# Moving two output gates and one merge gate ahead of the Strassen projections, projecting all value groups with `quad_tok`, and rescaling the side-work schedule

A Trainium2 kernel in Tile, reviewed for correctness before it was run.

## The reference

~~~python
import jax
import jax.numpy as jnp
from jax import lax
import numpy as np
D_MODEL = 2048
BATCH = 1
SEQ = 256
DEPTH = 1
GRID_W = 64
CTX_LEN = 256
EPS = 1e-6
ATT_HEADS = 16
ATT_KV_HEADS = 4
ATT_GROUP = ATT_HEADS // ATT_KV_HEADS
ATT_HEAD_DIM = 128
ATT_WIDTH = ATT_HEADS * ATT_HEAD_DIM
ATT_KV_WIDTH = ATT_KV_HEADS * ATT_HEAD_DIM
WINDOW = 128
Q_BLOCK = 128
ROPE_BASE = 10000.0
HG_HEADS = 16
HG_EXPAND = 128
HG_HEAD_V = 128
HG_FDIM = HG_HEADS * HG_EXPAND
HG_VDIM = HG_HEADS * HG_HEAD_V
CHUNK = 64
LB_REST_INIT = 1.5
N_BRANCH = 2
OFF_ATT_Q = 0
OFF_ATT_K = OFF_ATT_Q + ATT_WIDTH
OFF_ATT_V = OFF_ATT_K + ATT_KV_WIDTH
OFF_ATT_G = OFF_ATT_V + ATT_KV_WIDTH
OFF_HG_Q = OFF_ATT_G + ATT_WIDTH
OFF_HG_FF = OFF_HG_Q + HG_FDIM
OFF_HG_FB = OFF_HG_FF + HG_FDIM
OFF_HG_I = OFF_HG_FB + HG_FDIM
OFF_HG_G = OFF_HG_I + HG_VDIM
OFF_MERGE = OFF_HG_G + HG_VDIM
IN_COLS = OFF_MERGE + N_BRANCH * D_MODEL
kernel_name = 'hybrid_hgrn2_swa_sink_block'
def rmsnorm(x, gain):
    xf = x.astype(jnp.float32)
    y = xf * lax.rsqrt(jnp.mean(xf * xf, axis=-1, keepdims=True) + EPS)
    return (y * gain.astype(jnp.float32)).astype(x.dtype)
def split_columns(p):
    return (p[..., OFF_ATT_Q:OFF_ATT_K], p[..., OFF_ATT_K:OFF_ATT_V], p[..., OFF_ATT_V:OFF_ATT_G],
            p[..., OFF_ATT_G:OFF_HG_Q], p[..., OFF_HG_Q:OFF_HG_FF], p[..., OFF_HG_FF:OFF_HG_FB],
            p[..., OFF_HG_FB:OFF_HG_I], p[..., OFF_HG_I:OFF_HG_G], p[..., OFF_HG_G:OFF_MERGE],
            p[..., OFF_MERGE:OFF_MERGE + D_MODEL], p[..., OFF_MERGE + D_MODEL:IN_COLS])
def axial_rope_tables(rows, dtype):
    row = jnp.repeat(jnp.arange(rows, dtype=jnp.float32), GRID_W)
    col = jnp.tile(jnp.arange(GRID_W, dtype=jnp.float32), rows)
    half = ATT_HEAD_DIM // 2
    inv_freq = 1.0 / (ROPE_BASE ** (jnp.arange(0, half, 2, dtype=jnp.float32) / half))
    ang_r = row[:, None] * inv_freq[None, :]
    ang_c = col[:, None] * inv_freq[None, :]
    ang = jnp.concatenate([ang_r, ang_r, ang_c, ang_c], axis=-1)
    return jnp.cos(ang).astype(dtype), jnp.sin(ang).astype(dtype)
def apply_axial_rope(x, cos, sin):
    x1, x2, x3, x4 = jnp.split(x, 4, axis=-1)
    rot = jnp.concatenate([-x2, x1, -x4, x3], axis=-1)
    return x * cos[:, None, :] + rot * sin[:, None, :]
def sink_softmax_av(s, v, sink):
    sk = sink.astype(jnp.float32).reshape(ATT_KV_HEADS, ATT_GROUP)[None, :, :, None]
    m = jnp.maximum(jnp.max(s, axis=-1), sk)
    p = jnp.exp(s - m[..., None])
    den = jnp.sum(p, axis=-1) + jnp.exp(sk - m)
    p = (p / den[..., None]).astype(v.dtype)
    return jnp.einsum('bkgqn,bnkd->bqkgd', p, v)
def window_attention(q, k, v, k_ctx, v_ctx, sink):
    B, n = q.shape[0], q.shape[1]
    nb = n // Q_BLOCK
    span = Q_BLOCK + 2 * WINDOW
    qb = q.reshape(B, nb, Q_BLOCK, ATT_KV_HEADS, ATT_GROUP, ATT_HEAD_DIM).transpose(1, 0, 2, 3, 4, 5)
    pad = ((0, 0), (WINDOW, WINDOW), (0, 0), (0, 0))
    kp = jnp.pad(k, pad)
    vp = jnp.pad(v, pad)
    def block(args):
        qn, start = args
        kb = lax.dynamic_slice_in_dim(kp, start, span, axis=1)
        vb = lax.dynamic_slice_in_dim(vp, start, span, axis=1)
        qi = start + jnp.arange(Q_BLOCK)
        kj = start - WINDOW + jnp.arange(span)
        valid = (jnp.abs(qi[:, None] - kj[None, :]) <= WINDOW) & (kj >= 0)[None, :] & (kj < n)[None, :]
        s_lat = jnp.einsum('bqkgd,bskd->bkgqs', qn, kb).astype(jnp.float32)
        s_lat = jnp.where(valid, s_lat, -jnp.inf)
        s_ctx = jnp.einsum('bqkgd,bskd->bkgqs', qn, k_ctx).astype(jnp.float32)
        s = jnp.concatenate([s_lat, s_ctx], axis=-1)
        return sink_softmax_av(s, jnp.concatenate([vb, v_ctx], axis=1), sink)
    out = lax.map(block, (qb, jnp.arange(nb) * Q_BLOCK))
    return out.transpose(1, 0, 2, 3, 4, 5).reshape(B, n, ATT_WIDTH)
def context_attention(q_c, k_c, v_c, sink):
    B, L = q_c.shape[0], q_c.shape[1]
    qg = q_c.reshape(B, L, ATT_KV_HEADS, ATT_GROUP, ATT_HEAD_DIM)
    s = jnp.einsum('bqkgd,bskd->bkgqs', qg, k_c).astype(jnp.float32)
    return sink_softmax_av(s, v_c, sink).reshape(B, L, ATT_WIDTH)
def to_heads(a):
    B, T, _ = a.shape
    return a.reshape(B, T, HG_HEADS, -1).transpose(0, 2, 1, 3)
def hgrn_forget(z, lb):
    lbf = lb[None, None, :]
    f = lbf + (1.0 - lbf) * jax.nn.sigmoid(z.astype(jnp.float32))
    return to_heads(jnp.log(f)), to_heads(1.0 - f)
def hgrn2_scan(q, k, v, logf, s0):
    B, H, T, dk = q.shape
    dv = v.shape[-1]
    nc = T // CHUNK
    def chunks(a):
        return jnp.moveaxis(a.astype(jnp.float32).reshape(B, H, nc, CHUNK, a.shape[-1]), 2, 0)
    causal = jnp.tril(jnp.ones((CHUNK, CHUNK), dtype=bool))
    def step(S, inp):
        qc, kc, vc, gc = inp
        G = jnp.cumsum(gc, axis=2)
        G_end = G[:, :, -1:, :]
        o_inter = jnp.einsum('bhtk,bhkv->bhtv', qc * jnp.exp(G), S)
        diff = G[:, :, :, None, :] - G[:, :, None, :, :]
        decay = jnp.exp(jnp.where(causal[:, :, None], diff, -jnp.inf))
        A = jnp.einsum('bhtk,bhsk,bhtsk->bhts', qc, kc, decay)
        o = o_inter + jnp.einsum('bhts,bhsv->bhtv', A, vc)
        S_new = jnp.exp(G_end[:, :, 0, :, None]) * S + jnp.einsum('bhsk,bhsv->bhkv', kc * jnp.exp(G_end - G), vc)
        return S_new, o
    s_end, o = lax.scan(step, s0.astype(jnp.float32), (chunks(q), chunks(k), chunks(v), chunks(logf)))
    o = jnp.moveaxis(o, 0, 2).reshape(B, H, T, dv)
    return o, s_end
def hgrn2_final_state(k, v, logf):
    G = jnp.cumsum(logf, axis=2)
    w = k.astype(jnp.float32) * jnp.exp(G[:, :, -1:, :] - G)
    return jnp.einsum('bhsk,bhsv->bhkv', w, v.astype(jnp.float32))
def flip_t(a):
    return jnp.flip(a, axis=2)
def hgrn2_bidir(q, v, k_f, g_f, k_b, g_b, s_f, s_b):
    o_f, s_f_end = hgrn2_scan(q, k_f, v, g_f, s_f)
    o_b, s_b_end = hgrn2_scan(flip_t(q), flip_t(k_b), flip_t(v), flip_t(g_b), s_b)
    return o_f + flip_t(o_b), s_f_end, s_b_end
def hgrn_readout(o, gain, gate):
    B, H, T, dv = o.shape
    on = rmsnorm(o.transpose(0, 2, 1, 3), gain.reshape(H, dv)).reshape(B, T, H * dv)
    return on.astype(gate.dtype) * jax.nn.silu(gate)
def merge_and_project(att_branch, hg_branch, m_a, m_b, b_m, w_o_hgrn_l, w_o_attn_l, w_out_l):
    y_a = hg_branch @ w_o_hgrn_l
    y_b = att_branch @ w_o_attn_l
    y = jax.nn.sigmoid(m_a + b_m[0]) * y_a + jax.nn.sigmoid(m_b + b_m[1]) * y_b
    return y @ w_out_l
def setup_inputs(seed: int = 0) -> dict:
    key = jax.random.key(seed)
    ks = jax.random.split(key, 17)
    f32 = jnp.float32
    nrm = lambda k, shape: jax.random.normal(k, shape, dtype=f32)
    return {
        'x': nrm(ks[0], (BATCH, SEQ, D_MODEL)),
        'c': nrm(ks[1], (BATCH, D_MODEL)),
        'ctx': nrm(ks[2], (BATCH, CTX_LEN, D_MODEL)),
        'c_ctx': nrm(ks[3], (D_MODEL,)),
        'w_ada': nrm(ks[4], (DEPTH, D_MODEL, 3 * D_MODEL)) * (0.5 * D_MODEL ** -0.5),
        'b_ada': nrm(ks[5], (DEPTH, 3 * D_MODEL)) * 0.02,
        'norm_gain': 1.0 + 0.02 * nrm(ks[6], (DEPTH, D_MODEL)),
        'w_in': nrm(ks[7], (DEPTH, D_MODEL, IN_COLS)) * D_MODEL ** -0.5,
        'b_merge': nrm(ks[8], (DEPTH, N_BRANCH, D_MODEL)) * 0.02,
        'lb_logits_fwd': (0.1 * nrm(ks[9], (DEPTH + 1, HG_FDIM))).at[-1].add(LB_REST_INIT),
        'lb_logits_bwd': (0.1 * nrm(ks[10], (DEPTH + 1, HG_FDIM))).at[-1].add(LB_REST_INIT),
        'hgrn_norm_gain': 1.0 + 0.02 * nrm(ks[11], (DEPTH, HG_VDIM)),
        'w_o_hgrn': nrm(ks[12], (DEPTH, HG_VDIM, D_MODEL)) * HG_VDIM ** -0.5,
        'sink_logits': nrm(ks[13], (DEPTH, ATT_HEADS)) * 0.5,
        'w_o_attn': nrm(ks[14], (DEPTH, ATT_WIDTH, D_MODEL)) * ATT_WIDTH ** -0.5,
        'w_out': nrm(ks[15], (DEPTH, D_MODEL, D_MODEL)) * D_MODEL ** -0.5,
        'final_norm_gain': 1.0 + 0.02 * nrm(ks[16], (D_MODEL,)),
    }
def reference(x, c, ctx, c_ctx, w_ada, b_ada, norm_gain, w_in, b_merge, lb_logits_fwd, lb_logits_bwd,
              hgrn_norm_gain, w_o_hgrn, sink_logits, w_o_attn, w_out, final_norm_gain):
    B, n, _ = x.shape
    L = ctx.shape[1]
    rows = n // GRID_W
    cos, sin = axial_rope_tables(rows, x.dtype)
    q_scale = ATT_HEAD_DIM ** -0.5
    lb_f_all = jnp.cumsum(jax.nn.softmax(lb_logits_fwd.astype(jnp.float32), axis=0), axis=0)
    lb_b_all = jnp.cumsum(jax.nn.softmax(lb_logits_bwd.astype(jnp.float32), axis=0), axis=0)
    h, hc = x, ctx
    for l in range(DEPTH):
        last = l == DEPTH - 1
        mod = jax.nn.silu(c) @ w_ada[l] + b_ada[l]
        shift, scale, gate = jnp.split(mod[:, None, :], 3, axis=-1)
        mod_c = jax.nn.silu(c_ctx) @ w_ada[l] + b_ada[l]
        shift_c, scale_c, gate_c = jnp.split(mod_c, 3, axis=-1)
        xn = rmsnorm(h, norm_gain[l]) * (1.0 + scale) + shift
        cn = rmsnorm(hc, norm_gain[l]) * (1.0 + scale_c) + shift_c
        aq, ak, av, ag, hq, hff, hfb, hi, hg, ma, mb = split_columns(xn @ w_in[l])
        caq, cak, cav, cag, chq, chff, chfb, chi, chg, cma, cmb = split_columns(cn @ w_in[l])
        q = apply_axial_rope(aq.reshape(B, n, ATT_HEADS, ATT_HEAD_DIM), cos, sin) * q_scale
        k = apply_axial_rope(ak.reshape(B, n, ATT_KV_HEADS, ATT_HEAD_DIM), cos, sin)
        v = av.reshape(B, n, ATT_KV_HEADS, ATT_HEAD_DIM)
        k_c = cak.reshape(B, L, ATT_KV_HEADS, ATT_HEAD_DIM)
        v_c = cav.reshape(B, L, ATT_KV_HEADS, ATT_HEAD_DIM)
        att_branch = window_attention(q, k, v, k_c, v_c, sink_logits[l]) * jax.nn.silu(ag)
        g_f, k_f = hgrn_forget(hff, lb_f_all[l])
        g_b, k_b = hgrn_forget(hfb, lb_b_all[l])
        cg_f, ck_f = hgrn_forget(chff, lb_f_all[l])
        cg_b, ck_b = hgrn_forget(chfb, lb_b_all[l])
        v_h = to_heads(hi)
        cv_h = to_heads(chi)
        q_h = to_heads(jax.nn.silu(hq))
        if last:
            s_f = hgrn2_final_state(ck_f, cv_h, cg_f)
            s_b = hgrn2_final_state(flip_t(ck_b), flip_t(cv_h), flip_t(cg_b))
        else:
            cq_h = to_heads(jax.nn.silu(chq))
            zero = jnp.zeros((B, HG_HEADS, HG_EXPAND, HG_HEAD_V), jnp.float32)
            co, s_f, s_b = hgrn2_bidir(cq_h, cv_h, ck_f, cg_f, ck_b, cg_b, zero, zero)
            c_att = context_attention(caq.reshape(B, L, ATT_HEADS, ATT_HEAD_DIM) * q_scale, k_c, v_c,
                                      sink_logits[l]) * jax.nn.silu(cag)
            c_hg = hgrn_readout(co, hgrn_norm_gain[l], chg)
            hc = hc + gate_c * merge_and_project(c_att, c_hg, cma, cmb, b_merge[l],
                                                 w_o_hgrn[l], w_o_attn[l], w_out[l])
        o, _, _ = hgrn2_bidir(q_h, v_h, k_f, g_f, k_b, g_b, s_f, s_b)
        hg_branch = hgrn_readout(o, hgrn_norm_gain[l], hg)
        h = h + gate * merge_and_project(att_branch, hg_branch, ma, mb, b_merge[l],
                                         w_o_hgrn[l], w_o_attn[l], w_out[l])
    return rmsnorm(h, final_norm_gain)
_drawn_inputs = setup_inputs
def setup_inputs(seed=0):
    import zlib
    import numpy as np
    out = dict(_drawn_inputs(seed))
    spreads = {}
    factors = {'ctx': 6.502,
     'c_ctx': 3.121,
     'b_ada': 5.965,
     'norm_gain': 8.0,
     'b_merge': 21.596,
     'lb_logits_fwd': 2.936,
     'lb_logits_bwd': 2.984,
     'hgrn_norm_gain': 39.943,
     'sink_logits': 8.0,
     'final_norm_gain': 8.418}
    for name, (base, spread) in spreads.items():
        noise = np.random.default_rng([zlib.crc32(name.encode()), seed]).standard_normal(out[name].shape)
        drawn = base * np.exp(spread * noise) if base else spread * noise
        out[name] = jnp.asarray(drawn.astype(out[name].dtype))
    for name, factor in factors.items():
        out[name] = (out[name] * factor).astype(out[name].dtype)
    return out
~~~

## The kernel before

This version produced NaN or inf:

~~~text
NonfiniteError: ag3_146 has 65536 nan elements, 50%
~~~

Parts that the change does not touch are left out, as marked.

~~~python
from contextlib import ExitStack
import concourse.bass as bass
import concourse.tile as tile
from concourse import mybir
from concourse._compat import with_exitstack
F32 = mybir.dt.float32
F32R = mybir.dt.float32r
U8 = mybir.dt.uint8
AF = mybir.ActivationFunctionType
ALU = mybir.AluOpType
PSUM = bass.MemoryType.PSUM
P = 128
D = 2048
T = 256
KT = D // P
HD = 128
EPS = 1e-6
NEG = -3.0e38
PRIO = 100000
C_Q, C_K, C_V, C_G = 0, 2048, 2560, 3072
C_HQ, C_FF, C_FB, C_HI, C_HG = 5120, 7168, 9216, 11264, 13312
C_MA, C_MB = 15360, 17408
K_ID = 0
K_COS = 128
K_SIN = K_COS + 2 * HD
K_TRI = K_SIN + 2 * HD
K_END = K_TRI + 2 * P
LEVELS = (1, 2, 4, 8, 16)
@with_exitstack
def block_kernel(ctx: ExitStack, tc: tile.TileContext, x, c, cx, c_ctx, w_ada, b_ada, norm_gain, w_in,
# ... lines 31 to 33 left out
    def pl(name, bufs=1, **kw):
        return tc.tile_pool(name=name, bufs=bufs, **kw)
# ... lines 36 to 42 left out
    dram = ctx.enter_context(pl("dram", space=bass.MemoryType.DRAM))
    def row_bcast(src, n):
        return bass.AP(src.tensor, src.offset, [[0, P], [1, n]])
    def wload(w, row0, nk, col0, ncol, rp=None):
        raw = (rp or wp).tile([P, 1024], F32, tag="raw", name="raw", bufs=8 if rp else 5)
# ... lines 48 to 57 left out
    def wchunk(w, row0, nk, col0, ncol):
        cl = col0 if isinstance(col0, tuple) else (col0,)
        raw, rv = wload(w, row0, nk, cl, ncol)
        h = wp.tile([P, 1024], F32R, tag="wh", name="wh", bufs=3)
        lo = wp.tile([P, 1024], F32R, tag="wl", name="wl", bufs=3)
# ... lines 63 to 79 left out
    def bank(name="pj"):
        return pj.tile([P, 512], F32, tag="pj", name=name)
    def proj_tok_g(w, col0, src, toks):
        banks = [bank() for _ in toks]
        for k0 in range(0, KT, 2):
# ... lines 85 to 89 left out
    def result(g):
        while True:
            try:
                next(g)
            except StopIteration as e:
                return e.value
    def proj_tok(*a):
        return result(proj_tok_g(*a))
    def proj_col_chunk(banks, ch, k0, ntok, nk=4, j0=0):
# ... lines 99 to 123 left out
    def halves_sum(bank_, tag, bufs):
        o = base.tile([P, 512], F32, tag=tag, name="hsum", bufs=bufs)
# ... lines 126 to 128 left out
    cs = few.tile([P, K_END], F32, name="cs")
    ident = cs[:, K_ID: K_ID + P]
    mk = pad.tile([P, len(LEVELS), 32], U8, name="mk")
    crow = pad.tile([48, P], F32, name="crow")
    pad.tile([P, 88], F32, name="space0")
    mhalf = pad.tile([P, 8], F32, name="mhalf")
    pool.memset(mhalf, -0.5)
    xHL = base.tile([P, 2, KT, 512], F32R, tag="xHL", name="xHL")
    xH, xL = xHL[:, 0], xHL[:, 1]
    cols = pad.tile([P, P], F32, name="cols")
    lbc = pad.tile([P, 4, 16], F32, name="lbc")
# ... lines 140 to 143 left out
    def rstd_of(ss, n, rs):
        w = ss.shape[1]
        pool.tensor_scalar(rs, ss, 1.0 / n, EPS, op0=ALU.mult, op1=ALU.add)
        pool.tensor_tensor(rs, rs, mhalf[:, :w], op=ALU.pow)
    def x_st(kt, t):
        sl = slice(t * P, (t + 1) * P)
        return xH[:, kt, sl], xL[:, kt, sl]
# ... lines 151 to 156 left out
    def gate_end(acc, g):
        tq = ps.tile([P, 512], F32, tag="o" if g == 2 else "tp", name="tqg")
        for q in range(4):
            pe.transpose(tq[:, q * P: (q + 1) * P], acc[:, q * P: (q + 1) * P], ident)
        red = pad.tile([P, 4], F32, tag="redg", name="redg")
# ... lines 162 to 164 left out
    def forget(banks, d, h0, F):
        for i in range(2):
            sg = base.tile([P, 512], F32, tag="sm", name="sg", bufs=3)
# ... lines 168 to 170 left out
    cg = pad.tile([P, KT], F32, name="cg")
    gcol = few.tile([P, KT], F32, name="gcol")
    few.tile([P, 16], F32, name="space1")
    gate_rows = dram.tile([KT, P], F32, name="gate_rows")
    F_dr = [[dram.tile([P, 1024], F32, name=f"F{d}_{n}") for n in range(8)] for d in range(2)]
    v_dr = [[dram.tile([P, 1024], F32, name=f"v{g}_{t}") for t in range(2)] for g in range(4)]
    hg_dr = [dram.tile([P, 1024], F32, name=f"hg{g}") for g in range(4)]
    ma_dr = [dram.tile([P, 1024], F32, name=f"ma{n}") for n in range(4)]
    mb_dr = [dram.tile([P, 1024], F32, name=f"mb{n}") for n in range(4)]
    kv_dr = [[dram.tile([P, 1024], F32, name=f"kv{i}_{t}") for t in range(2)] for i in range(2)]
    qr_dr = [dram.tile([P, 1024], F32, name=f"qr{j}") for j in range(4)]
    q_dr = [[dram.tile([P, 1024], F32, name=f"q{j}_{z}") for z in range(2)] for j in range(4)]
    ag_dr = [dram.tile([P, 1024], F32, name=f"ag{j}") for j in range(4)]
    FIRST = (("F0", 2), ("F1", 1), ("F0", 2))
    with pl("st", reuse_waits="tile") as st:
        acc0 = fp.tile([P, 2, 512], F32, tag="acc", name="acc0")
        cT = acc0[:, 1, :].rearrange("p (k r) -> p k r", r=32)
        mod = st.tile([P, 2, KT, 2], F32, name="mod")
        rows = st.tile([48, P], F32, name="rows")
        rows2 = st.tile([80, P], F32, name="rows2")
        csig = st.tile([32, P], F32, name="csig")
        ssx = st.tile([P, 4], F32, name="ssx")
        ssy = st.tile([P, 4, 4], F32, name="ssy")
        rsx = st.tile([P, 4], F32, name="rsx")
        st.tile([P, 32], F32, name="space")
        X = st.tile([P, 4, D], F32, name="X")
        rv = lambda a: a.rearrange("(r p) -> r p", p=P)
        with tc.high_priority(3 * PRIO):
# ... lines 199 to 206 left out
            tp = ps.tile([P, 512], F32, tag="tp", name="tp")
# ... lines 208 to 214 left out
        tp = ps.tile([P, 512], F32, tag="tp", name="tp")
# ... lines 216 to 218 left out
        dgx = base.tile([P, 512], F32, tag="bb", name="dgx", bufs=2)
        ones = base.tile([P, 512], F32, tag="bb", name="onesx", bufs=2)[:, :P]
        pool.memset(ones, 1.0)
        rsb = acc0[:, 0, :]
        def turn_x(i):
            for n in range(4):
                junk = base.tile([P, 512], F32, tag="sm", name="junk", bufs=3)
# ... lines 226 to 244 left out
        def spread_rs():
            pr_ = ps.tile([P, 512], F32, tag="al2", name="prs")
# ... lines 247 to 249 left out
        def modulation(k, n):
            w = n * P
            pa = ps.tile([P, 512], F32, tag="al1", name="pa")
            for k0 in range(0, KT, 4):
                rv_ = st.tile([P, 2, 4, 256], F32, tag="raw", name="raw", bufs=4)[:, :, :, :w]
# ... lines 255 to 261 left out
            part = base.tile([P, 512], F32, tag="bb", name="part", bufs=2)
# ... lines 263 to 268 left out
            tq = ps.tile([P, 512], F32, tag="tp", name="tq")
            for q in range(2 * n):
                pe.transpose(tq[:, q * P: (q + 1) * P], part[:, q * P: (q + 1) * P], ident)
            red = st.tile([P, 4, 2], F32, tag="red", name="red", bufs=2)
# ... lines 273 to 283 left out
        def modulate(kt, between=None, behind=None):
            xm = base.tile([P, 512], F32, tag="sm", name="xm", bufs=3)
# ... lines 286 to 301 left out
        def bounds():
            tb = ps.tile([P, 512], F32, tag="tp", name="tp")
# ... lines 304 to 306 left out
            lm = st.tile([P, 2, 16], F32, name="lm")
            le = st.tile([P, 2, 2, 16], F32, name="le")
# ... lines 309 to 318 left out
        def first_highs(u, n):
            tg, nb = FIRST[u % 3]
            f = [wp.tile([P, 1024], F32R, tag=tg_, name=tg_, bufs=3)[:, : n * 512] for tg_ in ("wh", "wl")]
            qt = fp.tile([P, 2, 512], F32R, tag=tg, name="wq", bufs=nb)
# ... lines 323 to 361 left out
        def rest(n):
            idle = ps.tile([P, 512], F32, tag="tp", name="idle")
            for q in range(n):
                pe.transpose(idle[:, (q % 4) * P: (q % 4 + 1) * P], ident, ident)
        UNITS = [(k, 2) for k in range(0, KT, 2)]
        with tc.manual_schedule(engines={mybir.EngineType.PE, mybir.EngineType.SP}):
            for i in range(4):
                turn_x(i)
        pool.tensor_copy(rows2[:, 0:1], rsx[:80, 3:4])
        nc.gpsimd.dma_start(rows2[0:32, :], lb_f.rearrange("d (r p) -> (d r) p", p=P))
        nc.gpsimd.dma_start(rows2[32:64, :], lb_b.rearrange("d (r p) -> (d r) p", p=P))
        nc.gpsimd.dma_start(rows2[64:80, :], rv(hg_gain))
        with tc.manual_schedule(engines={mybir.EngineType.PE, mybir.EngineType.SP, mybir.EngineType.Activation,
                                         mybir.EngineType.DVE}):
# ... lines 376 to 386 left out
            first = [(bank(), bank()), (bank(), bank()),
                     tuple(ps.tile([P, 512], F32, tag=tg, name="pf") for tg in ("o", "al2"))]
            plan = {0: 2, 2: 3, 3: 9}
            for u, (k, n) in enumerate(UNITS):
                lows = first_highs(u, n)
                modulate(k, *lows)
# ... lines 393 to 397 left out
                if u == 3:
                    bounds()
                for i, _ in enumerate(first_pieces(first, u, k, n)):
                    take(after, plan.get(i, 0))
                    if i == 3 and u + 1 < len(UNITS):
                        first_loads(u + 1, *UNITS[u + 1])
        with tc.manual_schedule(engines={mybir.EngineType.PE, mybir.EngineType.SP}):
            for b, (d, h0) in enumerate(((0, 0), (1, 0), (0, 2))):
                tg, nb = FIRST[b]
                ff = fp.tile([P, 2, 512], F32, tag=tg, name="ff", bufs=nb)
                with tc.high_priority(2 * PRIO):
                    forget(first[b], d, h0, ff)
                nc.gpsimd.dma_start(F_dr[d][h0 // 2], ff.rearrange("p i t -> p (i t)"))
            nc.sync.dma_start(cs[:, P:], cst[:, P:])
        mkf = wp.tile([P, 1024], F32, tag="raw", name="mkf", bufs=5)[:, : 32 * len(LEVELS)]
# ... lines 413 to 415 left out
    def bank8():
        i = turn8[0] % 8
        turn8[0] += 1
        return bank() if i < 4 else ps.tile([P, 512], F32, tag=("tp", "o", "al1", "al2")[i - 4], name="pm")
    def half(a, h):
        return a.rearrange("p (a h t) -> p a h t", a=2, h=2)[:, :, h, :]
    def pairs_of(a):
        return a.rearrange("p (a t) -> p a t", a=2)
    def run(g):
        for _ in g:
            pass
    outs, tasks, task = [], [], [None]
    def send():
        while outs:
            o = outs.pop(0)
            nc.scalar.dma_start(*o[:2])
            tasks.extend(o[2:])
    def output_gate(g):
        bg = yield from proj_tok_g(w_in, C_HG + 512 * g, x_st, range(2))
        for t in range(2):
            sg = base.tile([P, 512], F32, tag="sm", name="sgg", bufs=3)
            act.activation(sg, bg[t], AF.Sigmoid)
            dve.tensor_tensor(sg, bg[t], sg, op=ALU.mult)
            outs.append((hg_dr[g][:, t * 512: (t + 1) * 512], sg))
    def gates():
        def fetch(g, k0):
            nc.gpsimd.dma_start(wg, w_ada[k0 * P: (k0 + 1) * P, 4096 + 512 * g: 4608 + 512 * g])
        fetch(0, 0)
        yield
# ... lines 445 to 452 left out
        tg = ps.tile([P, 512], F32, tag="tp", name="tgr")
        pe.transpose(tg[:KT, :P], gcol, ident)
        grow_ = base.tile([P, 512], F32, tag="sm", name="grow", bufs=3)
        act.activation(grow_[:KT, :P], tg[:KT, :P], AF.Copy)
        nc.gpsimd.dma_start(gate_rows, grow_[:KT, :P])
    with pl("sp", reuse_waits="tile") as sp:
        S = sp.tile([P, 2, 4, 8, T], F32R, name="S")
        t_at = [0]
        def tmp():
            t_at[0] ^= 1
            return sp.tile([P, 1024], F32, tag="T", name="T") if t_at[0] else \
                fp.tile([P, 1024], F32, tag="acc", name="T")
        def token_sums(g):
            def a(h, kh):
                return [X[:, 8 * kh + 4 * g: 8 * kh + 4 * g + 4, :].rearrange("p k (a h t) -> p k a h t", a=2, h=2)
# ... lines 468 to 470 left out
            def put(i, t):
                ks = slice(4 * g, 4 * g + 4)
                dst = [S[:, z, i, ks, :].rearrange("p k t -> p (k t)") for z in range(2)]
                act.activation(dst[0], t, AF.Copy)
                dve.tensor_tensor(dst[1], t, dst[0].bitcast(F32), op=ALU.subtract)
            def step(out, x_, y_, op):
# ... lines 477 to 494 left out
        ORDER = ((0, "b11", sides(0, 0)), (1, "t1", sums(0)), (2, "t2", sums(1)), (3, "b22", sums(3)),
                 (4, "t3", sums(2)), (5, "b21", sides(0, 1)), (6, "t4", sides(1, 1)))
        def combos(b):
            def sub(o, x_, y_):
                with tc.high_priority(PRIO):
                    dve.tensor_tensor(o, x_, y_, op=ALU.subtract)
            t = tmp()
# ... lines 502 to 512 left out
        def two(src):
            h = wp.tile([P, 1024], F32R, tag="wh", name="wh", bufs=3)
            lo = wp.tile([P, 1024], F32R, tag="wl", name="wl", bufs=3)
# ... lines 516 to 519 left out
        def quad_col(d, h0):
# ... lines 521 to 525 left out
            sg = [base.tile([P, 512], F32, tag="sm", name="sg", bufs=3) for _ in range(2)]
            s15 = fp.tile([P, 2, 512], F32, tag="F1", name="s15")
# ... lines 528 to 531 left out
            for (i, _, mv), src in zip(ORDER, combos(b)):
# ... lines 533 to 540 left out
                with tc.high_priority(2 * PRIO):
                    if i < 2:
                        act.activation(s15[:, i, :], m_[i], AF.Copy)
                    elif i == 2:
                        su = base.tile([P, 512], F32, tag="bb", name="su", bufs=2)
                        act.activation(su, m_[0], AF.Copy)
                    elif i == 3:
                        joined(m_[1], su, half(sg[1], 0))
                    elif i == 4:
                        joined(m_[0], s15[:, 1, :], half(sg[1], 1))
                    elif i == 5:
                        joined(m_[2], s15[:, 0, :], half(sg[0], 0))
                    else:
                        act.activation(half(sg[0], 1), pairs_of(m_[0][:, T:]), AF.Copy)
                        dve.tensor_tensor(half(sg[0], 1), pairs_of(m_[0][:, :T]), half(sg[0], 1), op=ALU.add)
            F = fp.tile([P, 2, 512], F32, tag="F0", name="F0", bufs=2)
            for i in (1, 0):
                act.activation(sg[i], sg[i], AF.Sigmoid)
                act.activation(F[:, i, :], sg[i], AF.Identity, scale=lbc[:, 2 + d, h0 + i: h0 + i + 1],
                               bias=lbc[:, d, h0 + i: h0 + i + 1])
            nc.scalar.dma_start(F_dr[d][h0 // 2], F.rearrange("p i t -> p (i t)"))
        def quad_tok(col0, dst):
            m_ = [None] * 7
            out = [fp.tile([P, 2, 512], F32, tag="F0", name="vo", bufs=2) for _ in range(2)]
# ... lines 565 to 567 left out
            def done_with(i):
                def place(t, c):
                    return out[t][:, :, c * T: (c + 1) * T]
                with tc.high_priority(2 * PRIO):
                    if i < 2:
                        sn[i] = base.tile([P, 512], F32, tag="sm", name="sn", bufs=3)
                        act.activation(sn[i], m_[i], AF.Copy)
                    elif i == 2:
                        sn[2] = base.tile([P, 512], F32, tag="bb", name="sn", bufs=2)
                        add(sn[2], m_[2], sn[0])
                    elif i == 3:
                        sn[3] = base.tile([P, 512], F32, tag="bb", name="sn", bufs=2)
# ... lines 580 to 588 left out
            for s in range(2):
                b = {n: wload(w_in, 1024 * (n[0] == "2") + 512 * s, 4, (col0 + T * (n[1] == "2"),), T)[0]
                     for n in ("11", "12", "22", "21")}
                for (i, _, st_), src in zip(ORDER, combos(b)):
# ... lines 593 to 608 left out
            for t in range(2):
                nc.gpsimd.dma_start(dst[t], out[t].rearrange("p a c -> p (a c)"))
        with tc.manual_schedule(engines={mybir.EngineType.PE}):
            bv0 = proj_tok(w_in, C_HI, x_st, range(4))
            for g in range(2):
                token_sums(g)
            for t in range(2):
                vo = fp.tile([P, 2, 512], F32, tag="F0", name="vo", bufs=2)
                with tc.high_priority(2 * PRIO):
                    act.activation(vo[:, 0, :], bv0[t], AF.Copy)
                    dve.tensor_copy(vo[:, 1, :], bv0[2 + t])
                nc.gpsimd.dma_start(v_dr[0][t], vo.rearrange("p a c -> p (a c)"))
            run(output_gate(0))
            send()
            for g in range(1, 4):
                quad_tok(C_HI + 512 * g, v_dr[g])
            for i, co in enumerate((C_K, C_V)):
                quad_tok(co, kv_dr[i])
            for n in range(1, 8):
                for d in range(2):
                    if (d, n) != (0, 1):
                        quad_col(d, 2 * n)
    def bias_row(row, n, late=None):
        bb = base.tile([P, 512], F32, tag="bb", name="bb", bufs=2)
        if late is not None:
            pool.tensor_copy(bb[:, 0:1], late)
        nc.gpsimd.dma_start(bb, row_bcast(b_merge[row: row + 1, n * 512: (n + 1) * 512], 512))
        return bb
    hp = ctx.enter_context(pl("hg", reuse_waits="tile"))
    bH = hp.tile([P, KT, T], F32R, name="bH")
    bL = hp.tile([P, KT, T], F32R, name="bL")
    zero = few.tile([P, 1], F32, name="zero")
    pool.memset(zero, 0.0)
    zeros = zero.to_broadcast([P, T])
    def ctx_decay(F, ds):
        rev = lambda a: bass.AP(a.tensor, a.offset + T - 2, [list(a.ap[0]), [-1, T - 1]])
        for d in ds:
            e = base.tile([P, 512], F32, tag="sm", name="e", bufs=3).rearrange("p (h t) -> p h t", h=2)
            for i in range(2):
                if d == 0:
                    pool.memset(e[:, i, T - 1: T], 1.0)
                    dve.tensor_tensor_scan(rev(e[:, i, 0: T - 1]), rev(F[0][:, i, T + 1: 512]), zeros[:, : T - 1], 1.0,
                                           ALU.mult, ALU.add)
                else:
                    pool.memset(e[:, i, 0:1], 1.0)
                    dve.tensor_tensor_scan(e[:, i, 1:T], F[1][:, i, T: 511], zeros[:, : T - 1], 1.0, ALU.mult, ALU.add)
            dve.scalar_tensor_tensor(F[d][:, :, T:], F[d][:, :, T:], -1.0, e, op0=ALU.add, op1=ALU.mult)
    def pair(g, p, F, banks_q):
        h0 = 4 * g + 2 * p
        v, vc = vv[:, 0], vv[:, 1]
        A = hp.tile([P, 4, 512], F32, tag="A", name="A")
        X2 = hp.tile([P, 2048], F32, tag="X2", name="X2")
        E = [F[d][:, :, T:] for d in range(2)]
        qk = hp.tile([P, 2, 512], F32, tag="qk", name="qk")
        qT, ksum = qk[:, 0, :], qk[:, 1, :]
        Kmt = hp.tile([P, 2, 512], F32, tag="Km", name="Kmt")
# ... lines 665 to 668 left out
        for i in range(2):
            qs = halves_sum(banks_q[i], "sm", 3)
            qi = qT[:, i * T: (i + 1) * T]
            act.activation(qi, qs, AF.Sigmoid)
            dve.tensor_tensor(qi, qi, qs, op=ALU.mult)
        dve.tensor_tensor(v3(A[:, 2, :]), v3(qT), F[0][:, :, 0:T], op=ALU.mult)
# ... lines 675 to 684 left out
        def copies(b):
            for slots, a in ((kslot, 0), (qslot, 1)):
                if b in slots:
                    dst, src = slots[b], mix(a, 3 - 2 * a, 0, 512, b)
                    if len(dst.shape) == 3:
                        for h in range(2):
                            act.activation(dst[:, h].rearrange("p (n two b) -> p n two b", two=2, b=b),
                                           mix(a, 3 - 2 * a, h * T, T, b), AF.Copy)
                    else:
                        act.activation(dst.rearrange("p (n two b) -> p n two b", two=2, b=b), src, AF.Copy)
        def cut(slot, t0, n):
            return slot[:, t0 // T, t0 % T: t0 % T + n] if len(slot.shape) == 3 else slot[:, t0: t0 + n]
# ... lines 697 to 712 left out
        def keep(al, c0, b):
            if b == 64:
                for c in range(2):
                    hf = slice(64 * c, 64 * c + 64)
                    act.activation(AT[hf, 0:4, 64 * (1 - c): 64 * (2 - c)],
                                   al[hf, c0: c0 + 256].rearrange("p (a b) -> p a b", a=4), AF.Copy)
                return
            src = al[:, c0: c0 + P].rearrange("p (a b) -> p a b", a=4)
            if b in (0, 32):
                act.activation(near[:, :, b: b + 32], src, AF.Copy)
            else:
                m = mk[:, LEVELS.index(b), :].unsqueeze(1).to_broadcast([P, 4, 32])
                dve.copy_predicated(near[:, :, 0:32], m, src)
        def spread():
            for g in range(4):
                rows = slice(32 * g, 32 * g + 32)
                for z in range(2):
                    c0 = 32 * (g ^ z)
                    act.activation(AT[rows, 0:4, c0: c0 + 32], near[rows, :, 32 * z: 32 * z + 32], AF.Copy)
        tots = {}
        def grow(b):
# ... lines 734 to 754 left out
        AT = X2[:, :512].rearrange("p (a t) -> p a t", a=4)
        near = X2[:, 512:768].rearrange("p (a b) -> p a b", a=4)
        TT = X2[:, 1024:]
        def al_bank():
            return ps.tile([P, 512], F32, tag=alt(), name="al")
        wT = X2[:, 1024:].rearrange("p (a s) -> p a s", a=8)
        for d in range(2):
            tw = ps.tile([P, 512], F32, tag=alt(), name="tw")
            for i in range(2):
                for s in range(2):
                    pe.transpose(tw[:, (2 * i + s) * P: (2 * i + s + 1) * P], E[d][:, i, s * P: (s + 1) * P], ident)
            act.activation(wT[:, 4 * d: 4 * d + 4, :], tw.rearrange("p (a b) -> p a b", a=4), AF.Copy)
        copies(1)
        yield 2.0
        for f in done:
            f()
        done[:] = []
        yield 0.5
        so = hp.tile([P, 2, 512], F32, tag="so", name="so")
        qslot[64] = so[:, 1]
        S = so[:, 0, :].rearrange("p (d h v) -> p d h v", d=2, h=2)
        sb = ps.tile([P, 512], F32, tag="o", name="sb")
        for d in range(2):
            for i in range(2):
                o = sb[:, (2 * d + i) * HD: (2 * d + i + 1) * HD]
                for s in range(2):
                    pe.matmul(o, wT[:, 4 * d + 2 * i + s, :], vc[:, s, i * HD: (i + 1) * HD],
                              start=s == 0, stop=s == 1)
        act.activation(so[:, 0, :], sb, AF.Copy, scale=-1.0)
        grow(1)
        copies(2)
        grow(2)
        copies(4)
        yield 1.75
        a1 = al_bank()
        for z, b in enumerate((0, 1, 2, 4)):
            level(a1, z * P, b)
        for b in (4, 8, 16, 32):
            grow(b)
            copies(2 * b)
        grow(64)
        for z, b in enumerate((0, 1, 2, 4)):
            keep(a1, z * P, b)
        yield 4.0
        a3, a4 = al_bank(), al_bank()
        for al, c0, b in ((a3, 0, 8), (a3, P, 16), (a3, 2 * P, 32), (a4, 0, 64)):
            level(al, c0, b)
        kt = ps.tile([P, 512], F32, tag="o", name="kt")
# ... lines 803 to 806 left out
        KT = Kmt[:, 0, :]
        act.activation(KT, kt, AF.Copy)
        for al, c0, b in ((a3, 0, 8), (a3, P, 16), (a3, 2 * P, 32), (a4, 0, 64)):
            keep(al, c0, b)
        spread()
        yield 1.25
        S2 = X2[:, 512:1024].rearrange("p (d h v) -> p d h v", d=2, h=2)
        own = al_bank()
        for d in range(2):
# ... lines 816 to 821 left out
                c0 = (2 * d + i) * HD
                dve.scalar_tensor_tensor(S2[:, d, i, :], S[:, d, i, :], tots[128][:, d, 2 * i + d: 2 * i + d + 1],
                                         own[:, c0: c0 + HD], op0=ALU.mult, op1=ALU.add)
        yield 1.25
        ob = ps.tile([P, 2, 2, HD], F32, tag="o", name="ob")
        for t in range(2):
            tq = slice(t * P, (t + 1) * P)
# ... lines 829 to 835 left out
        srs = few.tile([P, 8], F32, tag="ss", name="ss", bufs=2)
# ... lines 837 to 847 left out
        def turned():
            to = ps.tile([P, 2, 2, HD], F32, tag="tp", name="to")
# ... lines 850 to 852 left out
            for i in range(2):
                h = h0 + i
                gc = cols[:, 112 + h: 113 + h]
                tv = to[:, i].rearrange("p t v -> p (t v)")
                act.activation(bH[:, h, :], tv, AF.Copy, scale=gc)
                dve.scalar_tensor_tensor(bL[:, h, :], tv, gc, bH[:, h, :].bitcast(F32), op0=ALU.mult, op1=ALU.subtract)
        done[:] = [turned]
    done = []
    STEP = 24 * 512
    def weave(g, filler):
        ahead = step = 0
        while True:
            with tc.high_priority(2 * PRIO if 2 <= step < 6 else PRIO // 2):
                want = next(g, None)
            step += 1
            if want is None:
                break
            ahead -= want * STEP
            while ahead < 0:
                got = next(filler, None)
                if got is None:
                    break
                ahead += got
        run(filler)
    def load_values(g, p):
        cl = slice(p * T, (p + 1) * T)
        for z in (1, 0):
            for t in range(2):
                nc.gpsimd.dma_start(vv[:, z, t, :], v_dr[g][t].rearrange("p (a c) -> p a c", a=2)[:, z, cl])
        nc.gpsimd.dma_start(hg, hg_dr[g].rearrange("p (t c) -> p t c", t=2)[:, :, cl])
    def merge_out(row, n):
        bb = bias_row(row, n)
        bm = yield from proj_tok_g(w_in, (C_MA, C_MB)[row] + n * 512, x_st, range(2))
        for t in range(2):
            sg = base.tile([P, 512], F32, tag="sm", name="sgm", bufs=3)
            dve.tensor_tensor(sg, bm[t], bb, op=ALU.add)
            act.activation(sg, sg, AF.Sigmoid)
            nc.scalar.dma_start((ma_dr, mb_dr)[row][n][:, t * 512: (t + 1) * 512], sg)
    def rope(dst, src, t):
        cos = cs[:, K_COS + t * HD: K_COS + (t + 1) * HD].unsqueeze(1).unsqueeze(1).to_broadcast([P, 2, 2, HD])
        dve.tensor_tensor(dst, src.rearrange("p (r h d) -> p r h d", r=2, h=2), cos, op=ALU.mult)
        tmp = base.tile([P, 4, 2, 2, 32], F32, tag="bb", name="rt", bufs=2)
# ... lines 895 to 901 left out
    XH, XL = xH[:, :, T:], xL[:, :, T:]
    def split(dh, dl, src, **kw):
        act.activation(dh, src, AF.Copy, **kw)
        dve.tensor_tensor(dl, src, dh.bitcast(F32), op=ALU.subtract)
    def tasks_on():
        task[0] = (task[0]() if task[0] else None) or (tasks.pop(0)() if tasks else None)
    def turn_tile(src, dst, scale=1.0):
        tk = ps.tile([P, 512], F32, tag="tp", name="tkt")
        for j in range(4):
            pe.transpose(tk[:, j * P: (j + 1) * P], src[:, j * HD: (j + 1) * HD], ident)
        tk = tk.rearrange("p (r c) -> p r c", r=dst[0].shape[1])
        act.activation(dst[0], tk, AF.Copy, scale=scale)
        dve.scalar_tensor_tensor(dst[1], tk, scale, dst[0].bitcast(F32), op0=ALU.mult, op1=ALU.subtract)
    def attn_keys(z, t):
        def fetch():
            kr = base.tile([P, 512], F32, tag="sm", name="kr", bufs=3)
            nc.gpsimd.dma_start(kr, kv_dr[0][t][:, z * 512: (z + 1) * 512])
            dst = [X[:, z: 8: 2, t * P: (t + 1) * P] for X in (XH, XL)]
            if z:
                return lambda: turn_tile(kr, dst)
            def rotate():
                kx = base.tile([P, 512], F32, tag="sm", name="kx", bufs=3)
# ... lines 924 to 928 left out
    def attn_values():
        for t in range(4):
            vr = base.tile([P, 512], F32, tag="sm", name="vr", bufs=3)
            nc.gpsimd.dma_start(vr, kv_dr[1][t % 2][:, (t // 2) * 512: (t // 2 + 1) * 512])
            yield
            rows = slice(8 + 2 * t, 10 + 2 * t)
# ... lines 935 to 937 left out
    def attn_queries(j):
        def fetch(t):
            qr = base.tile([P, 512], F32, tag="sm", name="qr", bufs=3)
            nc.gpsimd.dma_start(qr, qr_dr[j][:, t * 512: (t + 1) * 512])
            def then():
                q = [XL[:, 8 + 4 * z + 2 * t: 10 + 4 * z + 2 * t, :] for z in range(2)]
                turn_tile(qr, q, HD ** -0.5)
                for z in range(2):
                    nc.gpsimd.dma_start(q_dr[j][z][:, t * 512: (t + 1) * 512].rearrange("p (r c) -> p r c", r=2),
                                        q[z].bitcast(F32))
            return then
        bq = yield from proj_tok_g(w_in, C_Q + 512 * j, x_st, range(2))
        for t in range(2):
            qr = base.tile([P, 512], F32, tag="sm", name="qr", bufs=3)
            rope(qr.rearrange("p (r h d) -> p r h d", r=2, h=2), bq[t], t)
            outs.append((qr_dr[j][:, t * 512: (t + 1) * 512], qr, lambda t=t: fetch(t)))
    def attn_gates(j):
        for hf in range(2):
            cols_ = proj_col_x_g(w_in, C_G + 512 * j + 256 * hf)
            for k in range(4):
                yield next(cols_)
                if k == 0 and outs:
                    with behind_chunk():
                        send()
            bg = result(cols_)
            for i, b in enumerate(bg):
                gs = halves_sum(b, "bb", 2)
                sg = base.tile([P, 512], F32, tag="sm", name="sga", bufs=3)[:, :T]
                act.activation(sg, gs, AF.Sigmoid)
                dve.tensor_tensor(sg, sg, gs, op=ALU.mult)
                c0 = (2 * hf + i) * T
                outs.append((ag_dr[j][:, c0: c0 + T], sg))
    def load_forgets(n):
        F = [None, None]
        for d in range(2):
            F[d] = fp.tile([P, 2, 512], F32, tag=f"F{d}", name=f"F{d}", bufs=2 - d)
            nc.gpsimd.dma_start(F[d].rearrange("p i t -> p (i t)"), F_dr[d][n])
            yield
        for d in range(2):
            with behind_chunk() if last_lo[0] else ExitStack():
                ctx_decay(F, (d,))
            yield
        return F
    def side_work():
        values, NB = attn_values(), 19
        tasks.extend(attn_keys(z, t) for z in range(2) for t in range(2))
        blocks = (output_gate(1), merge_out(0, 0), output_gate(2), attn_queries(0), merge_out(0, 1), output_gate(3),
                  attn_queries(1), merge_out(0, 2), attn_gates(0), merge_out(0, 3), attn_queries(2), merge_out(1, 0),
                  attn_gates(1), merge_out(1, 1), attn_queries(3), merge_out(1, 2), attn_gates(2), merge_out(1, 3),
                  attn_gates(3))
        for n, g in enumerate(blocks):
            for k, got in enumerate(g):
                yield got
                if outs and k == 0:
                    with behind_chunk():
                        send()
                if n > NB - 3:
                    next(values, None)
            yield 0
    side = side_work()
    SIDE = (20, 20, 20, 20, 20, 20, 20, 31)
    def inputs(n, res):
        units, F, at = 0, None, [2.5, 5, 6.5, 8]
        steps = load_forgets(n + 1) if n < 7 else iter(())
        for i in range(SIDE[n]):
            if i in (7, 10, 13, 16):
                tasks_on()
            got = next(side, None)
            if got is None:
                break
            units += got
# ... lines 1009 to 1012 left out
        if n < 7:
            F = result(steps)
            res[:] = [F, (yield from proj_col_x_g(w_in, C_HQ + 2 * (n + 1) * HD))]
        else:
            run(side)
    def with_gates(filler):
        for got in filler:
# ... lines 1020 to 1026 left out
    with tc.manual_schedule(engines={mybir.EngineType.PE}):
        accT = fp.tile([P, 2, 512], F32, tag="acc", name="acc")
        gate, count = gates(), [0]
        vv = hp.tile([P, 2, 2, T], F32, tag="v", name="v")
        hgw = hp.tile([P, 2, 512], F32, tag="gate", name="hgw")
        hg, wg = hgw[:, 0, :].rearrange("p (t c) -> p t c", t=2), hgw[:, 1, :]
        with tc.high_priority(2 * PRIO):
            res = [result(load_forgets(0)), None]
        res[1] = result(proj_col_x_g(w_in, C_HQ))
        for n in range(8):
            load_values(n // 2, n % 2)
# ... lines 1038 to 1046 left out
    def part_a(n):
        by = yield from proj_tok_g(w_oh, n * 512, b_st, range(2))
        merged.extend((n, t, by[t]) for t in range(2))
    run(gate)
    def k_mov(j):
        return XH[:, 2 * j: 2 * j + 2, :], XL[:, 2 * j: 2 * j + 2, :]
# ... lines 1053 to 1056 left out
    Q_TAGS = (("v", "qk"), ("gate", "so"))
    G_TAGS = ((hp, "Km"), (fp, "acc"))
    def gt_tile(j, shape, name):
        po, tg = G_TAGS[j % 2]
        return po.tile(shape, F32, tag=tg, name=name)
    at = hp
    with tc.manual_schedule(engines={mybir.EngineType.PE}):
        sk = few.tile([P, 16], F32, name="sk")
        pool.tensor_copy(sk[:, 0:1], gcol[:, 0:1])
        nc.gpsimd.dma_start(sk, row_bcast(sink, 16))
        def load_queries(j, st):
            st["q"] = [at.tile([P, 2, 4, P], F32R, tag=tg, name="qTa") for tg in Q_TAGS[j % 2]]
            for z in range(2):
                nc.gpsimd.dma_start(st["q"][z].rearrange("p a h t -> p (a h t)"), q_dr[j][z])
        def load_gates(j, st):
            st["g"] = gt_tile(j, [P, 4, T], "ga")
            nc.gpsimd.dma_start(st["g"].rearrange("p h t -> p (h t)"), ag_dr[j])
        def attend(sts):
            prs, pTs = {}, {}
            def scores(n):
                j, t, i = n // 8, n // 4 % 2, n % 4
                h = 4 * j + i
                sc = ps.tile([P, 512], F32, tag=alt(), name="sc")
# ... lines 1080 to 1082 left out
                mx = few.tile([P, 4], F32, tag="mx", name="mx", bufs=4)
# ... lines 1084 to 1087 left out
                pr = base.tile([P, 512], F32, tag=tg, name="pr", bufs=nb)
# ... lines 1089 to 1094 left out
            def turned(n):
                i = n % 4
                if i == 0:
                    pTs[n // 4] = [at.tile([P, 4, 4, P], F32R, tag=tg, name="pT") for tg in ("A", "X2")]
                pT = pTs[n // 4]
                tk = ps.tile([P, 4, P], F32, tag="tp", name="tkp")
# ... lines 1101 to 1103 left out
            def values(m):
                j, t = m // 2, m % 2
                pT = pTs[m]
                ob = ps.tile([P, 512], F32, tag="o", name="oba")
                for kt in range(4):
                    mm3(ob, v_st(kt, j), [X[:, kt].rearrange("p h t -> p (h t)") for X in pT], kt == 0, kt == 3)
                br = base.tile([P, 4, P], F32, tag="bb", name="br", bufs=2)
# ... lines 1111 to 1148 left out
        def load_y(n):
            y[n] = hp.tile([P, 2, 512], F32, tag="qk", name="y") if n == 3 else \
                fp.tile([P, 2, 512], F32, tag="F0" if n < 2 else "F1", name="y", bufs=2 if n < 2 else 1)
# ... lines 1152 to 1159 left out
    xv = [at.tile([P, D], F32, tag=tg, name="xv") for tg in ("A", "X2")]
    fg = [at.tile([P, 1024], F32, tag="v", name="fg"), None]
    gt = [at.tile([P, 1024], F32, tag=tg, name="gt") for tg in Q_TAGS[1]]
# ... lines 1163 to 1167 left out
    def part_b(n):
        by = proj_tok(w_oa, n * 512, x_st, range(2))
        for t in range(2):
            yt = base.tile([P, 512], F32, tag="sm", name="yt", bufs=3)
            dve.tensor_tensor(yt, by[t], sgb[n][:, t, :], op=ALU.mult)
            dve.tensor_tensor(y[n][:, t, :], y[n][:, t, :], yt, op=ALU.add)
        tks = [ps.tile([P, 4, P], F32, tag=tg, name="tky") for tg in ("tp", "o")]
# ... lines 1175 to 1192 left out
    fin = few.tile([P, 16], F32, name="fin")
    ssf = fin[:, :10].rearrange("p (t n) -> p t n", t=2)
    rsf = fin[:, 10:12]
    def settle(t, bo, c0, width, slot):
        cl = slice(c0, c0 + width)
        ch = slice(c0 % 1024, c0 % 1024 + width)
        ht = base.tile([P, 512], F32, tag="bb", name="ht", bufs=2)[:, :width]
        dve.tensor_tensor(ht, bo, gt[c0 // 1024][:, ch], op=ALU.mult)
        dve.tensor_tensor(xv[t][:, cl], xv[t][:, cl], ht, op=ALU.add)
        sq = base.tile([P, 512], F32, tag="sm", name="fsq", bufs=3)[:, :width]
        act.activation(sq, xv[t][:, cl], AF.Square, accum_out=ssf[:, t, slot: slot + 1])
        dve.tensor_tensor(xv[t][:, cl], xv[t][:, cl], fg[c0 // 1024][:, ch], op=ALU.mult)
    lw = [fp.tile([P, 4, 256], F32, tag=tg, name="lw", bufs=nb) for tg, nb in FIRST] + \
        [fp.tile([P, 4, 256], F32, tag="acc", name="lw")]
    fg[1] = at.tile([P, 1024], F32, tag="qk", name="fg")
# ... lines 1208 to 1236 left out
    for t in range(2):
# ... lines 1238 to 1241 left out
        with tc.high_priority(PRIO):
# ... lines 1243 to 1245 left out
            sq = base.tile([P, 512], F32, tag="sm", name="fsq", bufs=3)[:, :256]
# ... lines 1247 to 1280 left out
def kernel(**inputs):
# ... lines 1282 to 1296 left out
    for name, v in ins.items():
        v = np.ascontiguousarray(v)
        arrays[f"in_{name}_dram"] = v
        args.append(nc.dram_tensor(f"in_{name}_dram", v.shape, mybir.dt.from_np(v.dtype), kind="ExternalInput").ap())
    args.append(nc.dram_tensor("out_0_dram", (T, D), F32, kind="ExternalOutput").ap())
# ... lines 1302 to 1306 left out
~~~

## The change

The change takes `output_gate(1)`, `output_gate(2)` and `merge_out(0, 0)` out of the work woven between the HGRN pairs. They now run at the start of the `sp` section, where the plain projections cover the DVE and ACT work of `token_sums`. Value group 0 now uses the seven-product `quad_tok` path like the other groups, instead of a plain four-tile projection. The side list shrinks from 19 to 16 blocks, and `SIDE`, `NB` and the amounts that `pair` yields are scaled to match.

~~~diff
--- before.py
+++ after.py
@@ -436,8 +436,22 @@
             sg = base.tile([P, 512], F32, tag="sm", name="sgg", bufs=3)
             act.activation(sg, bg[t], AF.Sigmoid)
             dve.tensor_tensor(sg, bg[t], sg, op=ALU.mult)
             outs.append((hg_dr[g][:, t * 512: (t + 1) * 512], sg))
+    def bias_row(row, n, late=None):
+        bb = base.tile([P, 512], F32, tag="bb", name="bb", bufs=2)
+        if late is not None:
+            pool.tensor_copy(bb[:, 0:1], late)
+        nc.gpsimd.dma_start(bb, row_bcast(b_merge[row: row + 1, n * 512: (n + 1) * 512], 512))
+        return bb
+    def merge_out(row, n):
+        bb = bias_row(row, n)
+        bm = yield from proj_tok_g(w_in, (C_MA, C_MB)[row] + n * 512, x_st, range(2))
+        for t in range(2):
+            sg = base.tile([P, 512], F32, tag="sm", name="sgm", bufs=3)
+            dve.tensor_tensor(sg, bm[t], bb, op=ALU.add)
+            act.activation(sg, sg, AF.Sigmoid)
+            nc.scalar.dma_start((ma_dr, mb_dr)[row][n][:, t * 512: (t + 1) * 512], sg)
     def gates():
         def fetch(g, k0):
             nc.gpsimd.dma_start(wg, w_ada[k0 * P: (k0 + 1) * P, 4096 + 512 * g: 4608 + 512 * g])
         fetch(0, 0)
@@ -608,33 +622,21 @@
                         done_with(i)
             for t in range(2):
                 nc.gpsimd.dma_start(dst[t], out[t].rearrange("p a c -> p (a c)"))
         with tc.manual_schedule(engines={mybir.EngineType.PE}):
-            bv0 = proj_tok(w_in, C_HI, x_st, range(4))
-            for g in range(2):
-                token_sums(g)
-            for t in range(2):
-                vo = fp.tile([P, 2, 512], F32, tag="F0", name="vo", bufs=2)
-                with tc.high_priority(2 * PRIO):
-                    act.activation(vo[:, 0, :], bv0[t], AF.Copy)
-                    dve.tensor_copy(vo[:, 1, :], bv0[2 + t])
-                nc.gpsimd.dma_start(v_dr[0][t], vo.rearrange("p a c -> p (a c)"))
-            run(output_gate(0))
-            send()
-            for g in range(1, 4):
+            for n, g in enumerate((output_gate(0), output_gate(1), output_gate(2), merge_out(0, 0))):
+                run(g)
+                send()
+                if n < 2:
+                    token_sums(n)
+            for g in range(4):
                 quad_tok(C_HI + 512 * g, v_dr[g])
             for i, co in enumerate((C_K, C_V)):
                 quad_tok(co, kv_dr[i])
             for n in range(1, 8):
                 for d in range(2):
                     if (d, n) != (0, 1):
                         quad_col(d, 2 * n)
-    def bias_row(row, n, late=None):
-        bb = base.tile([P, 512], F32, tag="bb", name="bb", bufs=2)
-        if late is not None:
-            pool.tensor_copy(bb[:, 0:1], late)
-        nc.gpsimd.dma_start(bb, row_bcast(b_merge[row: row + 1, n * 512: (n + 1) * 512], 512))
-        return bb
     hp = ctx.enter_context(pl("hg", reuse_waits="tile"))
     bH = hp.tile([P, KT, T], F32R, name="bH")
     bL = hp.tile([P, KT, T], F32R, name="bL")
     zero = few.tile([P, 1], F32, name="zero")
@@ -764,9 +766,9 @@
                 for s in range(2):
                     pe.transpose(tw[:, (2 * i + s) * P: (2 * i + s + 1) * P], E[d][:, i, s * P: (s + 1) * P], ident)
             act.activation(wT[:, 4 * d: 4 * d + 4, :], tw.rearrange("p (a b) -> p a b", a=4), AF.Copy)
         copies(1)
-        yield 2.0
+        yield 1.75
         for f in done:
             f()
         done[:] = []
         yield 0.5
@@ -784,9 +786,9 @@
         grow(1)
         copies(2)
         grow(2)
         copies(4)
-        yield 1.75
+        yield 1.5
         a1 = al_bank()
         for z, b in enumerate((0, 1, 2, 4)):
             level(a1, z * P, b)
         for b in (4, 8, 16, 32):
@@ -794,9 +796,9 @@
             copies(2 * b)
         grow(64)
         for z, b in enumerate((0, 1, 2, 4)):
             keep(a1, z * P, b)
-        yield 4.0
+        yield 3.5
         a3, a4 = al_bank(), al_bank()
         for al, c0, b in ((a3, 0, 8), (a3, P, 16), (a3, 2 * P, 32), (a4, 0, 64)):
             level(al, c0, b)
         kt = ps.tile([P, 512], F32, tag="o", name="kt")
@@ -808,9 +810,9 @@
         act.activation(KT, kt, AF.Copy)
         for al, c0, b in ((a3, 0, 8), (a3, P, 16), (a3, 2 * P, 32), (a4, 0, 64)):
             keep(al, c0, b)
         spread()
-        yield 1.25
+        yield 1.0
         S2 = X2[:, 512:1024].rearrange("p (d h v) -> p d h v", d=2, h=2)
         own = al_bank()
         for d in range(2):
             for i in range(2):
@@ -821,9 +823,9 @@
             for i in range(2):
                 c0 = (2 * d + i) * HD
                 dve.scalar_tensor_tensor(S2[:, d, i, :], S[:, d, i, :], tots[128][:, d, 2 * i + d: 2 * i + d + 1],
                                          own[:, c0: c0 + HD], op0=ALU.mult, op1=ALU.add)
-        yield 1.25
+        yield 1.0
         ob = ps.tile([P, 2, 2, HD], F32, tag="o", name="ob")
         for t in range(2):
             tq = slice(t * P, (t + 1) * P)
             for i in range(2):
@@ -879,16 +881,8 @@
         for z in (1, 0):
             for t in range(2):
                 nc.gpsimd.dma_start(vv[:, z, t, :], v_dr[g][t].rearrange("p (a c) -> p a c", a=2)[:, z, cl])
         nc.gpsimd.dma_start(hg, hg_dr[g].rearrange("p (t c) -> p t c", t=2)[:, :, cl])
-    def merge_out(row, n):
-        bb = bias_row(row, n)
-        bm = yield from proj_tok_g(w_in, (C_MA, C_MB)[row] + n * 512, x_st, range(2))
-        for t in range(2):
-            sg = base.tile([P, 512], F32, tag="sm", name="sgm", bufs=3)
-            dve.tensor_tensor(sg, bm[t], bb, op=ALU.add)
-            act.activation(sg, sg, AF.Sigmoid)
-            nc.scalar.dma_start((ma_dr, mb_dr)[row][n][:, t * 512: (t + 1) * 512], sg)
     def rope(dst, src, t):
         cos = cs[:, K_COS + t * HD: K_COS + (t + 1) * HD].unsqueeze(1).unsqueeze(1).to_broadcast([P, 2, 2, HD])
         dve.tensor_tensor(dst, src.rearrange("p (r h d) -> p r h d", r=2, h=2), cos, op=ALU.mult)
         tmp = base.tile([P, 4, 2, 2, 32], F32, tag="bb", name="rt", bufs=2)
@@ -978,11 +972,11 @@
                 ctx_decay(F, (d,))
             yield
         return F
     def side_work():
-        values, NB = attn_values(), 19
+        values, NB = attn_values(), 16
         tasks.extend(attn_keys(z, t) for z in range(2) for t in range(2))
-        blocks = (output_gate(1), merge_out(0, 0), output_gate(2), attn_queries(0), merge_out(0, 1), output_gate(3),
+        blocks = (attn_queries(0), merge_out(0, 1), output_gate(3),
                   attn_queries(1), merge_out(0, 2), attn_gates(0), merge_out(0, 3), attn_queries(2), merge_out(1, 0),
                   attn_gates(1), merge_out(1, 1), attn_queries(3), merge_out(1, 2), attn_gates(2), merge_out(1, 3),
                   attn_gates(3))
         for n, g in enumerate(blocks):
@@ -994,9 +988,9 @@
                 if n > NB - 3:
                     next(values, None)
             yield 0
     side = side_work()
-    SIDE = (20, 20, 20, 20, 20, 20, 20, 31)
+    SIDE = (17, 17, 17, 17, 17, 17, 17, 25)
     def inputs(n, res):
         units, F, at = 0, None, [2.5, 5, 6.5, 8]
         steps = load_forgets(n + 1) if n < 7 else iter(())
         for i in range(SIDE[n]):
~~~

## The check

The check is the build for the chip, then a run in the instruction-level simulator with its race detector on. The run must end, and the outputs must be finite and agree with the reference within bounds. The ways it can end:

A. it passes
B. a data race: two accesses to the same memory (SBUF, PSUM or DRAM) that nothing orders, a PSUM bank conflict among them
C. a semaphore race: a wait that different increments can meet, or an increment or clear that is not ordered with a wait and can change what the wait sees
D. deadlock or hang: instructions wait on each other for ever, whether the build finds the cycle, the simulator stops, or the run times out
E. NaN or inf turns up in an output or on the way
F. wrong values: finite, but they differ from the reference by more than the check allows
G. a read of memory that was never written or still holds another tile's data, or an access out of bounds
H. the build refuses the kernel: no space, an operand or instruction that the hardware rules do not allow, or a check of the builder such as low-precision accumulation
I. the chip stops the program with an error

## The review, before the run

**Moved definitions.** `bias_row` and `merge_out` now sit before `gates`. They use `row_bcast`, `proj_tok_g`, `x_st`, `ma_dr` and `mb_dr`, all defined earlier. The four generators are created together, but each body runs only inside `run(g)`. Safe.

**First section, slots.** Each output gate holds two `"sm"` tiles of three, and `send()` follows at once. `merge_out` takes one `"bb"` slot of two and frees it after its second DVE add. That add depends on PE work ahead of the quads. No new tile shape or pool appears, so space is unchanged.

**Value group 0.** `quad_tok(C_HI, v_dr[0])` runs after both `token_sums` calls, so `S` is complete. It writes both tiles of `v_dr[0]`, as the removed code did. The seven-product error is already accepted for groups 1 to 3.

**Side counts.** The old `SIDE` sums to 7·20+31 = 171 = 19·9, so a block has eight chunk yields plus `yield 0`. The new sum is 7·17+25 = 144 = 16·9. The list holds 16 blocks and `NB` is 16. If the last `at` threshold is missed with fewer units, `F = result(steps)` still finishes the loads.

**Tasks against values.** Query staging and the values share rows 8 to 15 of `XL`, so order matters.
- `attn_queries(3)` is block 11 and is sent at side step 109, which is `i = 7` of `n = 6`. `tasks_on()` then runs at `i = 10, 13, 16`, exactly the three calls that two tasks need. `range(17)` does include 16.
- Earlier tasks have drained by then: the keys and query 0 end at `n = 2, i = 7`, query 1 at `n = 2, i = 13`, and query 2 at `n = 4, i = 13`.
- Values start in block 14, at step 127, after all of this. Safe.

**Interleaving and deadlock.** Pending outputs hold two `"sm"` slots between a block's end and the next block's `k == 0`. Their DMAs wait only behind a weight chunk already due, whose slots depend on earlier PE work. No cycle is visible, though the phase against `pair` has moved.

**The deferred outputs at the end.** This is the place to trust least. `attn_gates` only queues its results, with `outs.append((ag_dr[j][:, c0: c0 + T], sg))`. In the visible code they are stored by three kinds of call:
- the new `send()` in the `sp` section;
- the one in `side_work` under `if outs and k == 0`, after the next block's first yield;
- the one in `attn_gates` under `if k == 0 and outs`.

Follow the last block, `attn_gates(3)`. Its `hf = 0` results go out at `k == 0` of `hf = 1`. Its `hf = 1` results are appended after the last chunk yield. Control then returns to `side_work`, the inner loop ends, `yield 0` is given and there is no next block. `run(side)` only exhausts the generator and sends nothing.

Two entries stay in `outs`: `c0 = 512` and `c0 = 768`, each 128·256 = 32768 elements. Together they are 65536 elements, half of `ag_dr[3]`. That is exactly the previous failure: `ag3_146 has 65536 nan elements, 50%`. It implies that the omitted tail has no flush before `load_gates(3, st)` either.

The change leaves the tail alone. `attn_gates(3)` is still last, and the added `send()` calls all come long before it. `load_gates` therefore still reads an `ag_dr[3]` whose second half was never written, and the simulator has filled it with NaN. A `send()` after `run(side)` is what is missing.

**Other failures.** A race is unlikely because Tile orders these accesses. A build deadlock from the new phase is the main rival.

Chances: A 6%, B 1%, C 1%, D 5%, E 82%, F 1%, G 3%, H 1%, I 0%.

Forecast: E

## The result

The version produced NaN or inf.

~~~text
NonfiniteError: ag3_146 has 65536 nan elements, 50%
~~~

## The repair

A later version passed the same check. Against the failing version:

~~~diff
--- before.py
+++ after.py
@@ -982,18 +982,19 @@
         for n, g in enumerate(blocks):
             for k, got in enumerate(g):
                 yield got
                 if outs and k == 0:
                     with behind_chunk():
                         send()
                 if n > NB - 3:
                     next(values, None)
             yield 0
+        send()
     side = side_work()
     SIDE = (17, 17, 17, 17, 17, 17, 17, 25)
     def inputs(n, res):
         units, F, at = 0, None, [2.5, 5, 6.5, 8]
         steps = load_forgets(n + 1) if n < 7 else iter(())
         for i in range(SIDE[n]):
             if i in (7, 10, 13, 16):
                 tasks_on()
             got = next(side, None)
~~~

## Why

`attn_gates` does not store its results when it makes them. It queues them: `outs.append((ag_dr[j][:, c0: c0 + T], sg))`. The store to DRAM is issued only when someone calls `send()`.

Inside the side work there are two such calls, and both need a later chunk. One is in `side_work`, under `if outs and k == 0`, after the first yield of a block. The other is in `attn_gates`, under `if k == 0 and outs`, after the first chunk of a half.

For every block but the last, the next block's first chunk empties the queue. For example, the second half of `attn_gates(2)` goes out at the first chunk of `merge_out(1, 3)`.

The last block is `attn_gates(3)`.
- Its `hf = 0` results go out at `k == 0` of `hf = 1`.
- Its `hf = 1` results are appended after the fourth chunk of that half.
- The generator then ends, `side_work` gives `yield 0`, and the loop over `blocks` is over.
- `run(side)` exhausts the generator but calls no `send()`.

The two queued stores have `c0 = (2 * 1 + 0) * 256 = 512` and `c0 = 768`. Each covers 128 × 256 = 32768 elements, together 65536. `ag_dr[3]`, named `ag3`, is `[P, 1024]`, or 131072 elements. So exactly half is never written and keeps the simulator's NaN fill. This gives `ag3_146 has 65536 nan elements, 50%`.

`load_gates(3, st)` later reads the whole tile. The order is sound; the writer simply does not exist.

The message is the same before and after the change under review. The change shortens `blocks` at the front, moves four generators earlier and rescales counts, but `attn_gates(3)` stays last. The new `send()` in the `sp` section runs long before that block. None of the changed lines causes the failure, and none removes it.

The repair is one line: `send()` after the loop in `side_work`. It runs when the generator is resumed after its last `yield 0`, which `run(side)` forces at `n = 7` if the loop over `SIDE[7]` has not done so already. It issues the two missing `nc.scalar.dma_start` stores, so all four quarters of `ag_dr[3]` are written before the attention section reads them. These entries have only two elements, so `tasks.extend(o[2:])` adds nothing. This is a cure: the missing data is now delivered. The line is alone in the repair, and the later version passed the same check.

The evidence does not settle whether the check raised the error at the DMA that reads the tile or in a scan of the tensor. The suffix `146` is not explained either. Both leave the cause unchanged.

## On a chip

Yes. By the code, the second half of `ag_dr[3]` holds the gates of heads 14 and 15 and would be loaded with whatever bytes the DRAM held, so the output would most likely be silently wrong, or not finite if those bytes were not. This rests on the code; no run on a chip is shown.

## The review in hindsight

The review named the fault, its letter and the remedy. The step that decided it was following the last block to its end: "Its `hf = 1` results are appended after the last chunk yield", then finding no next block to send them. It then closed the argument with arithmetic: two entries of 32768 elements make the 65536, half of the tile, of the earlier failure.

It also checked that the change leaves that tail alone, by noting that `attn_gates(3)` "is still last" and that the new `send()` calls come before it. That ruled out the idea that a large reschedule had repaired the failure on the way.

It proposed a `send()` after `run(side)`. The repair puts it at the end of `side_work`, which `run(side)` drives to its end. In the visible code the two places do the same, though the review's place was not run.

## What to carry to other kernels

Where results are queued and sent on the next trip of a loop, follow the last trip: if it leaves anything in the queue, something after the loop has to empty it. When a failing message gives an element count, compare it with the sizes of the entries that could be left over, as 2 × 32768 did here. A change that only reorders or shortens the list of work does not mend this while the same producer stays last, so check each change against the earlier failure before taking it as fixed.
